# Reworked short-convolution row layout and deeper filter pipeline, with the filter energy sums accumulated in DRAM

A Trainium2 kernel in Tile, reviewed for correctness before it was run.

## The reference

~~~python
import math
import jax, jax.numpy as jnp
from jax import lax
import numpy as np
D_MODEL = 1024
BATCH = 1
SEQ = 2048
DEPTH = 1
A_WIDTH = D_MODEL // 2
A_GROUPS = 8
A_GROUP_DIM = A_WIDTH // A_GROUPS
CHUNK = 128
B_WIDTH = D_MODEL // 2
HYENA_ORDER = 2
SHORT_CONV = 3
FILTER_EMB = 33
FILTER_HIDDEN = 64
N_DIRS = 2
DECAY_TARGET = 1e-2
FAST_DECAY_PCT = 0.3
SLOW_DECAY_PCT = 1.5
DECAY_SHIFT = 0.05
N_BRANCHES = 2
D_FF = 4 * D_MODEL
EPS = 1e-6
IN_COLS = 2 * A_WIDTH + (HYENA_ORDER + 1) * B_WIDTH + N_BRANCHES * D_MODEL
kernel_name = "hybrid_gmlp_hyena_encoder_block"
def rmsnorm(x, g):
    xf = x.astype(jnp.float32)
    r = xf * lax.rsqrt(jnp.mean(xf * xf, axis=-1, keepdims=True) + EPS)
    return (r * g.astype(jnp.float32)).astype(x.dtype)
def layernorm(x, g):
    xf = x.astype(jnp.float32)
    mu = jnp.mean(xf, axis=-1, keepdims=True)
    var = jnp.mean(jnp.square(xf - mu), axis=-1, keepdims=True)
    return ((xf - mu) * lax.rsqrt(var + EPS) * g.astype(jnp.float32)).astype(x.dtype)
def spatial_gating(z, v_gain, w_s, b_s):
    u, v = jnp.split(z, 2, axis=-1)
    v = layernorm(v, v_gain)
    bsz, L, _ = v.shape
    vc = v.reshape(bsz, L // CHUNK, CHUNK, A_GROUPS, A_GROUP_DIM)
    s = jnp.einsum('gts,bcsgd->bctgd', w_s, vc) + b_s.T[None, None, :, :, None]
    return u * s.reshape(bsz, L, A_WIDTH)
def short_conv(z, w, b):
    L = z.shape[1]
    half = SHORT_CONV // 2
    zp = jnp.pad(z, ((0, 0), (half, half), (0, 0)))
    return sum(zp[:, k:k + L] * w[k] for k in range(SHORT_CONV)) + b
def hyena_filters(L, w1, b1, f1, w2, b2, f2, w3):
    f32 = jnp.float32
    t = jnp.linspace(0.0, 1.0, L, dtype=f32)[:, None]
    bands = (FILTER_EMB - 1) // 2
    w = 2.0 * math.pi * jnp.arange(L, dtype=f32)[:, None] / L
    fr = jnp.linspace(1e-4, bands - 1, bands, dtype=f32)[None, :]
    feats = jnp.concatenate([t, jnp.cos(fr * w), -jnp.sin(fr * w)], axis=-1)
    h = jnp.sin(f1.astype(f32) * (feats @ w1.astype(f32) + b1.astype(f32)))
    h = jnp.sin(f2.astype(f32) * (h @ w2.astype(f32) + b2.astype(f32)))
    h = (h @ w3.astype(f32)).reshape(L, HYENA_ORDER, N_DIRS, B_WIDTH)
    max_decay = math.log(DECAY_TARGET) / FAST_DECAY_PCT
    min_decay = math.log(DECAY_TARGET) / SLOW_DECAY_PCT
    deltas = jnp.abs(jnp.linspace(min_decay, max_decay, B_WIDTH, dtype=f32))
    decay = jnp.exp(-t[:, :, None, None] * deltas)
    h = h * (decay + DECAY_SHIFT)
    return h * lax.rsqrt(jnp.sum(h * h, axis=(0, 2), keepdims=True) + EPS)
def bidir_fft_conv(z, h_fwd, h_bwd, skip):
    L, C = h_fwd.shape
    k = jnp.concatenate([h_fwd.at[0].add(h_bwd[0]),
                         jnp.zeros((1, C), jnp.float32),
                         h_bwd[:0:-1]], axis=0)
    kf = jnp.fft.rfft(k, axis=0)
    zf32 = z.astype(jnp.float32)
    zf = jnp.fft.rfft(zf32, n=2 * L, axis=1)
    y = jnp.fft.irfft(zf * kf[None], n=2 * L, axis=1)[:, :L]
    return (y + zf32 * skip.astype(jnp.float32)).astype(z.dtype)
def hyena_mixer(p, conv_w, conv_b, w1, b1, f1, w2, b2, f2, w3, skip):
    L = p.shape[1]
    pc = short_conv(p, conv_w, conv_b)
    x1, x2, v = jnp.split(pc, HYENA_ORDER + 1, axis=-1)
    filt = hyena_filters(L, w1, b1, f1, w2, b2, f2, w3)
    z = v
    z = x1 * bidir_fft_conv(z, filt[:, 0, 0], filt[:, 0, 1], skip[0])
    z = x2 * bidir_fft_conv(z, filt[:, 1, 0], filt[:, 1, 1], skip[1])
    return z
def setup_inputs(seed: int = 0) -> dict:
    key = jax.random.key(seed)
    ks = jax.random.split(key, 32)
    nrm = lambda k, s, sc: jax.random.normal(k, s, jnp.float32) * sc
    gain = lambda k, s: 1.0 + 0.02 * jax.random.normal(k, s, jnp.float32)
    Dp = DEPTH
    return {
        "x": nrm(ks[0], (BATCH, SEQ, D_MODEL), 1.0),
        "g_pre_mix": gain(ks[1], (Dp, D_MODEL)),
        "w_in": nrm(ks[2], (Dp, D_MODEL, IN_COLS), D_MODEL ** -0.5),
        "a_v_gain": gain(ks[3], (Dp, A_WIDTH)),
        "a_w_s": nrm(ks[4], (Dp, A_GROUPS, CHUNK, CHUNK), CHUNK ** -0.5),
        "a_b_s": gain(ks[5], (Dp, A_GROUPS, CHUNK)),
        "w_out_a": nrm(ks[6], (Dp, A_WIDTH, D_MODEL), A_WIDTH ** -0.5),
        "b_conv_w": nrm(ks[7], (Dp, SHORT_CONV, (HYENA_ORDER + 1) * B_WIDTH), SHORT_CONV ** -0.5),
        "b_conv_b": nrm(ks[8], (Dp, (HYENA_ORDER + 1) * B_WIDTH), 0.02),
        "b_filt_w1": nrm(ks[9], (Dp, FILTER_EMB, FILTER_HIDDEN), FILTER_EMB ** -0.5),
        "b_filt_b1": nrm(ks[10], (Dp, FILTER_HIDDEN), 0.02),
        "b_filt_f1": gain(ks[11], (Dp, FILTER_HIDDEN)),
        "b_filt_w2": nrm(ks[12], (Dp, FILTER_HIDDEN, FILTER_HIDDEN), FILTER_HIDDEN ** -0.5),
        "b_filt_b2": nrm(ks[13], (Dp, FILTER_HIDDEN), 0.02),
        "b_filt_f2": gain(ks[14], (Dp, FILTER_HIDDEN)),
        "b_filt_w3": nrm(ks[15], (Dp, FILTER_HIDDEN, HYENA_ORDER * N_DIRS * B_WIDTH), FILTER_HIDDEN ** -0.5),
        "b_skip": nrm(ks[16], (Dp, HYENA_ORDER, B_WIDTH), 1.0),
        "w_out_b": nrm(ks[17], (Dp, B_WIDTH, D_MODEL), B_WIDTH ** -0.5),
        "w_o": nrm(ks[18], (Dp, D_MODEL, D_MODEL), D_MODEL ** -0.5),
        "g_post_mix": gain(ks[19], (Dp, D_MODEL)),
        "g_pre_ffn": gain(ks[20], (Dp, D_MODEL)),
        "w_ff1": nrm(ks[21], (Dp, D_MODEL, D_FF), D_MODEL ** -0.5),
        "w_ff2": nrm(ks[22], (Dp, D_FF, D_MODEL), D_FF ** -0.5),
        "g_post_ffn": gain(ks[23], (Dp, D_MODEL)),
    }
def reference(x, g_pre_mix, w_in, a_v_gain, a_w_s, a_b_s, w_out_a, b_conv_w, b_conv_b,
              b_filt_w1, b_filt_b1, b_filt_f1, b_filt_w2, b_filt_b2, b_filt_f2, b_filt_w3,
              b_skip, w_out_b, w_o, g_post_mix, g_pre_ffn, w_ff1, w_ff2, g_post_ffn):
    h = x
    split_a = 2 * A_WIDTH
    split_b = split_a + (HYENA_ORDER + 1) * B_WIDTH
    for i in range(DEPTH):
        xn = rmsnorm(h, g_pre_mix[i])
        p = jnp.einsum('bld,dc->blc', xn, w_in[i])
        p_a, p_b, p_g = p[..., :split_a], p[..., split_a:split_b], p[..., split_b:]
        y_a = spatial_gating(jax.nn.gelu(p_a), a_v_gain[i], a_w_s[i], a_b_s[i])
        y_a = jnp.einsum('blc,cd->bld', y_a, w_out_a[i])
        y_b = hyena_mixer(p_b, b_conv_w[i], b_conv_b[i], b_filt_w1[i], b_filt_b1[i],
                          b_filt_f1[i], b_filt_w2[i], b_filt_b2[i], b_filt_f2[i],
                          b_filt_w3[i], b_skip[i])
        y_b = jnp.einsum('blc,cd->bld', y_b, w_out_b[i])
        g_a, g_b = jnp.split(jax.nn.sigmoid(p_g), N_BRANCHES, axis=-1)
        m = jnp.einsum('bld,de->ble', g_a * y_a + g_b * y_b, w_o[i])
        h = h + rmsnorm(m, g_post_mix[i])
        hn = rmsnorm(h, g_pre_ffn[i])
        f = jnp.square(jax.nn.relu(jnp.einsum('bld,df->blf', hn, w_ff1[i])))
        f = jnp.einsum('blf,fd->bld', f, w_ff2[i])
        h = h + rmsnorm(f, g_post_ffn[i])
    return h
_first_inputs = setup_inputs
def setup_inputs(seed=0):
    import zlib
    import numpy as np
    out = dict(_first_inputs(seed))
    spreads = {}
    factors = {'a_v_gain': 33.195,
     'a_b_s': 30.065,
     'b_filt_f1': 6.13,
     'b_filt_f2': 16.889,
     'g_post_mix': 3.784,
     'g_pre_ffn': 14.055,
     'g_post_ffn': 18.381,
     'b_conv_b': 4.674}
    for name, (base, spread) in spreads.items():
        noise = np.random.default_rng([zlib.crc32(name.encode()), seed]).standard_normal(out[name].shape)
        drawn = base * np.exp(spread * noise) if base else spread * noise
        out[name] = __import__('jax').numpy.asarray(drawn.astype(out[name].dtype))
    for name, factor in factors.items():
        out[name] = (out[name] * factor).astype(out[name].dtype)
    return out
_drawn_inputs = setup_inputs
def setup_inputs(seed=0):
    import zlib
    import numpy as np
    out = dict(_drawn_inputs(seed))
    spreads = {}
    factors = {'a_v_gain': 13.457,
     'a_b_s': 13.405,
     'b_conv_b': 17.233,
     'b_filt_f2': 14.733,
     'g_post_ffn': 8.603,
     'b_filt_b2': 2.824}
    for name, (base, spread) in spreads.items():
        noise = np.random.default_rng([zlib.crc32(name.encode()), seed]).standard_normal(out[name].shape)
        drawn = base * np.exp(spread * noise) if base else spread * noise
        out[name] = __import__('jax').numpy.asarray(drawn.astype(out[name].dtype))
    for name, factor in factors.items():
        out[name] = (out[name] * factor).astype(out[name].dtype)
    return out
~~~

## The kernel before

This version passed the check below.

Parts that the change does not touch are left out, as marked.

~~~python
import concourse.bass as bass
import concourse.tile as tile
from concourse import mybir
from concourse.masks import make_identity
from contextlib import ExitStack
F32 = mybir.dt.float32
F32R = mybir.dt.float32r
BF16 = mybir.dt.bfloat16
I32 = mybir.dt.int32
AF = mybir.ActivationFunctionType
OP = mybir.AluOpType
PSUM = bass.MemoryType.PSUM
DRAM = bass.MemoryType.DRAM
T, D, CB, FF = 2048, 1024, 512, 4096
Q = 512
EPS = 1e-6
TWO_PI_A = 6.28125
TWO_PI_B = 0.0019350051879882812
TWO_PI_C = 3.0199159819567529e-07
ROUND = 12582912.0
UNIT = 5.2
W_LEAD, W_MLP, W_FILTER, W_STAGE1, W_BLOCK, W_BACK0, W_BACK1 = 25.5, 8.25, 5.8, 2.69, 4.32, 6.17, 5.39
class Kernel:
    def __init__(self, tc, io):
        self.tc, self.nc, self.io = tc, tc.nc, io
    def split(self, hi, lo, src, hi_eng="act", lo_eng="dve"):
        nc = self.nc
        if hi_eng == "act":
            nc.scalar.copy(hi, src)
        elif hi_eng == "pool":
            nc.gpsimd.tensor_copy(hi, src)
        else:
            nc.vector.tensor_copy(hi, src)
        e = nc.gpsimd if lo_eng == "pool" else nc.vector
        e.tensor_tensor(lo, src, hi.bitcast(F32), op=OP.subtract)
    def mm3(self, ps, a, b, start, stop, **kw):
        mm = self.nc.tensor.matmul
        mm(ps, a[0], b[0], start=start, stop=False, **kw)
        mm(ps, a[0], b[1], start=False, stop=False, **kw)
        mm(ps, a[1], b[0], start=False, stop=stop, **kw)
    def rsqrt(self, pool, a, n, tag):
        v = self.nc.vector
        y = pool.tile([128, n], F32, name=tag + "_y")
        t = pool.tile([128, n], F32, name=tag + "_t")
        v.tensor_scalar(t.bitcast(I32), a.bitcast(I32), 1, None, op0=OP.arith_shift_right)
        v.tensor_scalar(y.bitcast(I32), t.bitcast(I32), -1.0, float(0x5f3759df), op0=OP.mult, op1=OP.add)
        if n == 1:
            h = pool.tile([128, 1], F32, name=tag + "_h")
# ... lines 49 to 57 left out
    def rstd(self, pool, ss, n, count, tag):
        a = pool.tile([128, n], F32, name=tag + "_a")
        self.nc.vector.tensor_scalar(a, ss, 1.0 / count, EPS, op0=OP.mult, op1=OP.add)
        return self.rsqrt(pool, a, n, tag)
    def load_rows(self, src):
        xs = []
        for i in range(4):
            x = self.xp.tile([128, D], F32, name="nt_x")
            self.nc.sync.dma_start(x, src[i * 128:(i + 1) * 128, :])
            xs.append(x)
        return xs
    def rms(self, xs, single):
        n = 1 if single else 4
        ss = [self.small.tile([128, n], F32, name=f"nt_s{i}") for i in range(4 // n)]
        col = lambda a, i: a[i] if single else a[0][:, i:i + 1]
        for i, x in enumerate(xs):
            j = self.junk.tile([128, D], BF16, name="nt_j")
            self.nc.scalar.activation(j, x, AF.Square, accum_out=col(ss, i))
        r = [self.rstd(self.small, s, n, D, f"nt{i}") for i, s in enumerate(ss)]
        return [col(r, i) for i in range(4)]
    def norm_rows(self, src):
        xs = self.load_rows(src)
        for x, r in zip(xs, self.rms(xs, False)):
            self.nc.vector.tensor_scalar(x, x, r, None, op0=OP.mult)
        return xs
    def norm_t(self, xs, gain, hi, lo, k):
        nc = self.nc
        p = self.ps.tile([128, Q], F32, name="ta")
        for i in range(4):
            nc.tensor.transpose(p[:, i * 128:(i + 1) * 128], xs[i][:, k * 128:(k + 1) * 128], self.ident)
        nc.scalar.activation(hi[:, k, :], p, AF.Copy, scale=gain[:, k:k + 1])
        nc.vector.scalar_tensor_tensor(lo[:, k, :], p, gain[:, k:k + 1], hi[:, k, :].bitcast(F32),
                                       op0=OP.mult, op1=OP.subtract)
    def row_scale(self, q, single=False):
        nc = self.nc
        xs = self.load_rows(self.rows(q))
        d = self.junk.tile([128, Q], F32, name="nt_d", bufs=2)
# ... lines 95 to 98 left out
    def load_xt(self, q, tiles=None):
        xt = []
        for i in range(4):
            t = tiles[i] if tiles else self.xp.tile([128, D], F32, name="nt_x")
            self.nc.sync.dma_start(t.rearrange("p (k n) -> p k n", k=2), self.io["xt"][q][:, 2 * i:2 * i + 2, :])
            xt.append(t)
            yield xt
    def scale_t(self, xt, rb, gain, hi, lo, k):
        nc = self.nc
        v = xt[k // 2][:, Q * (k % 2):Q * (k % 2) + Q]
        nc.vector.scalar_tensor_tensor(v, v, gain[:, k:k + 1], rb, op0=OP.mult, op1=OP.mult)
        self.split(hi[:, k, :], lo[:, k, :], v)
    def rows(self, q):
        return self.io["x"][q * Q:(q + 1) * Q, :]
    def xtiles(self, pool):
        return pool.tile([128, 8, Q], F32R, name="xh"), pool.tile([128, 8, Q], F32R, name="xl")
    def weights(self, raws, sps, srcs, tag="w", ahead=2, raw_bufs=2, first=None, queue=None, late=0):
# ... lines 116 to 120 left out
        def cut(n, sh):
            sp = sps[n % len(sps)]
            return sp.tile(sh, F32R, name=tag + "_hi"), sp.tile(sh, F32R, name=tag + "_lo")
        def stream():
            for i in range(len(srcs)):
                while len(raw) < min(i + 1 + ahead, len(srcs)):
                    ap, shape = srcs[len(raw)]
                    t = raws[len(raw) % len(raws)].tile(shape, F32, name=tag + "_raw", bufs=raw_bufs)
                    n = len(raw)
                    (nc.sync if n < late else nc.gpsimd if n == late > 0 else queue or nc.sync).dma_start(t, ap)
                    raw.append(t)
                    while len(done) < min(len(raw) - ahead + 1, len(srcs)):
                        n = len(done)
                        sh = srcs[n][1]
                        h = cut(n, sh)
                        self.split(h[0], h[1], raw[n], *(["act", "pool"] if n < late else []))
                        done.append(h)
                while len(done) < min(i + 2, len(srcs)):
                    n = len(done)
                    sh = srcs[n][1]
                    h = cut(n, sh)
                    self.split(h[0], h[1], raw[n], *(["act", "pool"] if n < late else []))
                    done.append(h)
                yield done[i]
        return stream()
    def gemm_t(self, w, x, kn):
        p = self.ps.tile([128, Q], F32, name="mm", bufs=self.mm_bufs)
# ... lines 148 to 150 left out
    def build(self):
        tc = self.tc
        with ExitStack() as st:
            E = lambda name, bufs, **kw: st.enter_context(tc.tile_pool(name=name, bufs=bufs, **kw))
# ... lines 155 to 164 left out
    def prologue(self):
        nc, io, c, d = self.nc, self.io, self.cst, self.dram
        self.ident = c.tile([128, 128], F32, name="ident")
        make_identity(nc, self.ident)
        self.ones = c.tile([128, 128], F32, name="one")
        nc.vector.memset(self.ones, 1.0)
        def load(name, shape, src=None):
            t = c.tile(shape, F32, name=name)
            nc.sync.dma_start(t, io[name] if src is None else src)
            return t
        self.gpm = load("gpm", [128, 8])
        self.gpf = load("gpf", [128, 8])
        dt = lambda name, shape, t=F32: d.tile(shape, t, name=name)
        self.pd = [dt(f"pd{c}", [128, 1024]) for c in range(12)]
        self.cvd = [dt(f"cv{i}", [16, 128, 4, 128]) for i in range(3)]
        self.z1d = [dt(f"z1d{j}", [128, 4, 128]) for j in range(16)]
        self.z2d = dt("z2d", [4, 128, 2, 32, 32])
        self.sk = [dt(f"sk{o}", [128, 32, 2, 512]) for o in range(2)]
        self.sf = [dt(f"sf{o}", [128, 32, 2, 512]) for o in range(2)]
        self.sg = [dt(f"sg{o}", [128, 32, 512]) for o in range(2)]
        self.xnd = [[dt(f"xnd{q}{i}", [128, 8, Q]) for i in range(2)] for q in range(2)]
        self.mad = [dt(f"mad{q}", [128, 8, Q]) for q in range(4)]
        self.gbd = [dt(f"gbd{q}", [128, 8, Q]) for q in range(4)]
        self.hd = [dt(f"hd{q}", [Q, D]) for q in range(4)]
        self.xtd = [[dt(f"xt{p}{i}", [128, 4, Q]) for i in range(7)] for p in range(2)]
        self.sd = [[[dt(f"sd{p}{c}{i}", [128, 4, Q]) for i in range(7)] for c in range(4)] for p in range(2)]
    def interleave(self, chain, filler, lead=0.0):
        debt = lead
# ... lines 193 to 200 left out
    def phase12(self, st):
        nc, tc, io = self.nc, self.tc, self.io
        E = lambda name, bufs, **kw: st.enter_context(tc.tile_pool(name=name, bufs=bufs, **kw))
# ... lines 204 to 215 left out
        self.win = self.weights(self.wraw, self.wsp, [(io["win"][c], [128, 8, 128]) for c in cols], queue=nc.scalar,
                                late=2)
        self.x = [None] * 4
        with ExitStack() as s1:
            F = lambda name, bufs, **kw: s1.enter_context(tc.tile_pool(name=name, bufs=bufs, **kw))
            self.xp = F("xp", 4)
            self.junk = F("junk", 1)
            self.f1 = F("f1", 1)
            self.f2 = F("f2", 2)
            self.cvp = F("cvp", 1)
            self.interleave(self.filters(), self.gen_b(order), W_LEAD)
        with ExitStack() as s2:
            F = lambda name, bufs, **kw: s2.enter_context(
                tc.tile_pool(name=name, bufs=bufs, reuse_waits="tile", **kw))
# ... lines 230 to 236 left out
    def mat_tiles(self, cst):
        t = lambda name, shape, dt=F32: cst.tile(shape, dt, name=name)
        self.cw, self.cb = t("cw", [128, 12, 3]), t("cb", [128, 12])
        self.skip, self.gv, self.rn = t("skip", [128, 2, 4]), t("gv", [128, 4]), t("rn", [128, 2, 4])
        self.mats = t("mat_h", [128, 6, 128], F32R), t("mat_l", [128, 6, 128], F32R)
# ... lines 242 to 244 left out
    def load_small(self):
        for name in ("cw", "cb", "skip", "gv"):
            self.nc.sync.dma_start(getattr(self, name), self.io[name])
    def spatial_mats(self):
        nc, io, cst = self.nc, self.io, self.c2
        self.ws = cst.tile([128, 8, 128], F32R, name="ws_h"), cst.tile([128, 8, 128], F32R, name="ws_l")
        raw = self.abv.tile([128, 8, 128], F32, name="a_v")
        nc.sync.dma_start(raw, io["ws"])
        self.split(self.ws[0], self.ws[1], raw)
        self.bs = cst.tile([128, 4, 128], F32, name="bs")
        b = io["bs"]
        for h in range(2):
            src = bass.AP(tensor=b.tensor, offset=b.offset + h * 128, ap=[[0, 64], [256, 4], [1, 128]])
            nc.sync.dma_start(self.bs[64 * h:64 * h + 64], src)
    def units_b(self, order, half):
        if half == 1:
# ... lines 261 to 265 left out
    def gen_b(self, order):
        nc, io = self.nc, self.io
        late = []
        def flush():
            while late:
                late.pop(0)()
        rb = {}
        def norm(q, ks):
            if q not in rb:
                rb[q] = self.ps.tile([128, Q], F32, name="ta")
                nc.tensor.matmul(rb[q], self.ones, next(rs[q]), start=True, stop=True)
            for k in ks:
                self.scale_t(xt[q], rb[q], self.gpm, *self.x[q], k)
        def keep(q):
            for j in range(2):
                nc.sync.dma_start(self.xnd[q][j], self.x[q][j].bitcast(F32))
        big = [self.cvp.tile([128, T + 2], F32, name="cv_p"), self.cvp.tile([128, T], F32, name="cv_o")]
        rs = [self.row_scale(q, q < 2) for q in range(4)]
        xt = [None] * 4
        next(rs[0])
        first = self.load_xt(0, [big[i // 2][:, D * (i % 2):D * (i % 2) + D] for i in range(4)])
        next(first)
        w0 = next(self.win)
        for xt[0] in first:
            pass
        for half in range(2):
            units = self.units_b(order, half)
            ws, pcs = {} if half else {order[0]: w0}, {}
            for n, (c, i) in enumerate(units):
                q = 2 * half + i
                if half == 0 and n == 0:
                    self.x[0] = self.xtiles(self.xn)
                    norm(0, range(8))
                    next(rs[1])
                if half == 0 and n == 1:
                    rs[1] = iter([next(rs[1])])
                    *_, xt[1] = self.load_xt(1)
                if half == 0 and n == 2:
                    self.x[1] = self.xtiles(self.xn)
                    norm(1, range(8))
                if half == 0 and n in (6, 10):
                    keep({6: 0, 10: 1}[n])
                if half == 1 and n == 1:
                    self.x[3] = self.xtiles(self.xn)
                    norm(3, range(8))
                if c not in ws:
                    ws[c] = next(self.win)
                    if half == 1:
                        pcs[c] = self.cvp.tile([128, T + 2], F32, name="cv_p")
                        nc.vector.memset(pcs[c][:, 0:1], 0.0)
                        nc.vector.memset(pcs[c][:, T + 1:T + 2], 0.0)
                        nc.sync.dma_start(pcs[c][:, 1:1025], self.pd[c])
                p = self.gemm_t(ws[c], self.x[q], 8)
                flush()
                if half == 0:
                    late.append(lambda p=p, c=c, i=i: self.keep_half(p, c, i))
                    if n == len(units) - 6:
                        next(rs[2])
                        rs[2] = iter([next(rs[2])])
                        *_, xt[2] = self.load_xt(2)
                    if n == len(units) - 3:
                        self.x[2] = self.xtiles(self.xn)
                    if n >= len(units) - 3:
                        norm(2, {3: range(0, 3), 2: range(3, 6), 1: range(6, 8)}[len(units) - n])
                    if n == len(units) - 1:
                        next(rs[3])
                        rs[3] = iter([next(rs[3])])
                        *_, xt[3] = self.load_xt(3)
                else:
                    late.append(lambda p=p, pc=pcs[c], i=i: nc.scalar.copy(pc[:, 1025 + Q * i:1025 + Q * i + Q], p))
                    if i == 1:
                        late.append(lambda pc=pcs[c], c=c: self.short_conv(pc, c))
                yield UNIT
        flush()
    def keep_half(self, p, c, i):
        nc = self.nc
        t = self.cvp.tile([128, Q], F32, name="cv_t", bufs=2)
        nc.scalar.copy(t, p)
        nc.sync.dma_start(self.pd[c][:, Q * i:Q * i + Q], t)
    def short_conv(self, pc, c):
        nc = self.nc
        cv = self.cvp.tile([128, T], F32, name="cv_o").rearrange("p (b a) -> p b a", a=64)
        for i in range(4):
            t = self.cvp.tile([128, Q], F32, name="cv_t", bufs=2)
            o = Q * i
            nc.scalar.activation(t, pc[:, o + 1:o + 1 + Q], AF.Identity, scale=self.cw[:, c, 1:2],
                                 bias=self.cb[:, c:c + 1])
            nc.vector.scalar_tensor_tensor(t, pc[:, o:o + Q], self.cw[:, c, 0:1], t, op0=OP.mult, op1=OP.add)
            dst = cv[:, :, 16 * i:16 * i + 16].rearrange("p b a -> p a b")
            nc.vector.scalar_tensor_tensor(dst, pc[:, o + 2:o + 2 + Q].rearrange("p (a b) -> p a b", b=32),
                                           self.cw[:, c, 2:3], t.rearrange("p (a b) -> p a b", b=32),
                                           op0=OP.mult, op1=OP.add)
        dst = self.cvd[c // 4][:, :, c % 4, :].rearrange("j p n -> p j n")
        nc.sync.dma_start(dst, cv.rearrange("p (j a) n -> p j (a n)", a=2))
    def sin_layer(self, p, b, f, out):
        nc, pool = self.nc, self.f2
        v = nc.vector
        y = pool.tile([128, Q], F32, name="f_hd")
        t = pool.tile([128, Q], F32, name="f_hd")
# ... lines 365 to 371 left out
    def ftile(self):
        return self.ps.tile([128, Q], F32, name="ft", bufs=4)
    def filters(self):
        nc, io, f1, f2 = self.nc, self.io, self.f1, self.f2
        fc = f1.tile([128, 4], F32, name="fc")
        for h in range(2):
            nc.sync.dma_start(fc[64 * h:64 * h + 64, :], io["fc"])
        w1 = f1.tile([66, 128], F32, name="fw1")
        w2 = f1.tile([128, 128], F32, name="fw2")
        nc.gpsimd.memset(w1, 0.0)
        nc.gpsimd.memset(w2, 0.0)
        for h in range(2):
            nc.sync.dma_start(w1[33 * h:33 * h + 33, 64 * h:64 * h + 64], io["fw1"])
            nc.sync.dma_start(w2[64 * h:64 * h + 64, 64 * h:64 * h + 64], io["fw2"])
        w3 = f1.tile([128, 2, 512], F32R, name="fw3_h"), f1.tile([128, 2, 512], F32R, name="fw3_l")
        for o in range(2):
            raw = f2.tile([128, 512], F32, name="fs", bufs=2)
            nc.sync.dma_start(raw, io["fw3"][:, o, :])
            self.split(w3[0][:, o, :], w3[1][:, o, :], raw)
        for i, name in enumerate(("e2", "e20", "er0", "ei0", "ei", "eib0")):
            raw = f2.tile([128, 2, 128], F32, name="df_r", bufs=1)
            nc.sync.dma_start(raw[:, 0, :], io[name])
            self.split(*self.M[name], raw[:, 0, :])
        gs = [[f1.tile([128, 4, 128], F32R, name=f"gs{i}{s}") for s in "hl"] for i in range(2)]
        for pair in gs:
            for g in pair:
                nc.gpsimd.memset(g[0:64, :, 64:128].bitcast(F32), 0.0)
                nc.gpsimd.memset(g[64:128, :, 0:64].bitcast(F32), 0.0)
        sq = f1.tile([128, 2, 512], F32, name="sq")
        nc.gpsimd.memset(sq, 0.0)
        g2 = f1.tile([128, T], F32, name="g2")
        h1 = {}
        for i in range(5):
            if i > 0:
                p = self.ftile()
                nc.tensor.matmul(p, w2, h1.pop(i - 1), start=True, stop=True)
                self.sin_layer(p, fc[:, 2:3], fc[:, 3:4], g2[:, (i - 1) * Q:i * Q])
            if i < 4:
                ft = f2.tile([66, Q], F32, name="f_h2", bufs=1)
                nc.sync.dma_start(ft, io["ft"][:, i * Q:(i + 1) * Q])
                p = self.ftile()
                nc.tensor.matmul(p, w1, ft, start=True, stop=True)
                h1[i] = f2.tile([128, Q], F32, name="fs", bufs=2)
                self.sin_layer(p, fc[:, 0:1], fc[:, 1:2], h1[i])
            if i == 1:
                self.load_small()
            yield W_MLP
        dec, df, pend = {}, {}, []
        def load(m):
            if m % 2 == 0:
                raw = f2.tile([128, 2, 128], F32, name="df_r", bufs=1)
                nc.sync.dma_start(raw, io["df"][:, m:m + 2, :])
                df[m // 2] = f2.tile([128, 2, 128], F32R, name="df_h"), f2.tile([128, 2, 128], F32R, name="df_l")
                self.split(*df[m // 2], raw)
            dec[m] = f2.tile([128, 512], F32, name="dec", bufs=3)
            nc.sync.dma_start(dec[m], io["dec"][m])
        def spread(i):
            for h in range(2):
                r = slice(64 * h, 64 * h + 64)
                self.split(gs[i % 2][0][r, :, r], gs[i % 2][1][r, :, r],
                           g2[r, 256 * i:256 * i + 256].rearrange("p (m n) -> p m n", n=64))
        def second(m, o, x):
            p = self.ftile()
            d = df[m // 2]
            self.mm3(p, (d[0][:, m % 2, :], d[1][:, m % 2, :]), x, True, True)
            s = f2.tile([128, 2, 512], F32R, name="f_s")
            self.split(s[:, 0], s[:, 1], p)
            nc.sync.dma_start(self.sk[o][:, m], s.bitcast(F32))
        spread(0)
        load(0)
        for m in range(33):
            if m < 31:
                load(m + 1)
            if m % 4 == 0 and m < 28:
                spread(m // 4 + 1)
            for a in pend:
                second(*a)
            pend = []
            if m == 32:
                break
            g = gs[(m // 4) % 2]
            for o in range(2):
                p = self.ftile()
                self.mm3(p, (g[0][:, m % 4, :], g[1][:, m % 4, :]), (w3[0][:, o, :], w3[1][:, o, :]), True, True)
                hd = f2.tile([128, 512], F32, name="f_hd")
                nc.vector.tensor_tensor(hd, p, dec[m], op=OP.mult)
                x = f2.tile([128, 512], F32R, name="f_hh"), f2.tile([128, 512], F32R, name="f_hl")
                self.split(*x, hd)
                h2 = f2.tile([128, 512], F32, name="f_h2", bufs=1)
                nc.scalar.activation(h2, hd, AF.Square)
                nc.gpsimd.tensor_tensor(sq[:, o, :], sq[:, o, :], h2, op=OP.add)
                pend.append((m, o, x))
            yield W_FILTER
        ones = f1.tile([128, 1], F32, name="ones")
        nc.vector.memset(ones, 1.0)
        p = self.ftile()
        for o in range(2):
            for t in range(4):
                i = o * 4 + t
                nc.tensor.matmul(p[:, i:i + 1], sq[:, o, t * 128:(t + 1) * 128], ones, start=True, stop=True)
        ss = f1.tile([128, 8], F32, name="f_ss")
        nc.vector.tensor_scalar(ss, p[:, 0:8], EPS, None, op0=OP.add)
        r = self.rsqrt(f1, ss, 8, "f")
        nc.vector.tensor_copy(self.rn.rearrange("p o t -> p (o t)"), r)
        yield 0.0
# ... lines 477 to 480 left out
    def gen_fft(self):
        nc, z = self.nc, self.z
        late = []
        def flush():
            while late:
                late.pop(0)()
        def tile(name, bufs, dt=F32):
            return z.tile([128, 512], dt, name=name, bufs=bufs)
        def pair():
            return z.tile([128, 2, 512], F32R, name="z_x", bufs=4)
        dzs, dzr = {}, {}
        dzl = [z.tile([128, 2, 128], F32R, name=f"dz_l{i}", bufs=1) for i in range(2)]
        for t in dzl:
            nc.gpsimd.memset(t[64:128].bitcast(F32), 0.0)
        def dz_load(n):
            if n < 32:
                dzr[n] = z.tile([128, 2, 128], F32, name="dz_r", bufs=2)
                nc.sync.dma_start(dzr[n], self.io["dz"][:, 2 * (n % 16):2 * (n % 16) + 2, :])
        def dz_cut(n):
            if n < 32:
                raw = dzr.pop(n)
                d = z.tile([128, 2, 128], F32R, name="dz_h", bufs=2), dzl[n % 2]
                nc.scalar.copy(d[0], raw)
                nc.vector.tensor_tensor(d[1][0:64], raw[0:64], d[0][0:64].bitcast(F32), op=OP.subtract)
                dzs[n] = d
        def turn(zi):
            p = self.ftile()
            for t in range(4):
                nc.tensor.transpose(p[:, t * 128:(t + 1) * 128], zi[:, t * 128:(t + 1) * 128], self.ident)
            x = tile("z_h", 2, F32R), tile("z_l", 2, F32R)
            for a in range(2):
                r = slice(64 * a, 64 * a + 64)
                nc.scalar.copy(x[a][0:64], p[r])
                nc.vector.tensor_tensor(x[a][64:128], p[r], x[a][0:64].bitcast(F32), op=OP.subtract)
            return x
        def stage1(o, j, x):
            d = dzs.pop(16 * o + j)
            for a in range(2):
                s = pair()
                p = self.ftile()
                nc.tensor.matmul(p, d[0][:, a, :], x[a], start=True, stop=False)
                nc.tensor.matmul(p, d[1][:, a, :], x[a], start=False, stop=True)
                self.split(s[:, 0], s[:, 1], p)
                late.append(lambda s=s, a=a: nc.sync.dma_start(self.sf[o][:, 2 * j + a], s.bitcast(F32)))
        dz_load(0)
        zin = {}
# ... lines 527 to 533 left out
        for j in range(17):
# ... lines 535 to 541 left out
            if j < 16:
                x = turn(zin.pop(j))
            yield W_STAGE1
        flush()
        yield 2 * UNIT
        for o in range(2):
# ... lines 548 to 555 left out
            old = None
            def back(b, yy):
                p = self.ftile()
                self.mm3(p, self.M["eib0" if b == 0 else "ei"], yy, True, True)
                g = tile("z_k", 3)
                nc.scalar.copy(g, p)
                late.append(lambda: nc.sync.dma_start(self.block(self.sg[o], b), g))
            for b in range(32):
                flush()
                x, k = [(t[:, 0], t[:, 1]) for t in raws.pop(b)]
                p = self.ftile()
                self.mm3(p, self.M["e20" if b == 0 else "e2"], x, True, True)
                kr = tile("z_kr", 2)
                if b == 0:
                    pr, pi = self.ftile(), self.ftile()
                    self.mm3(pr, self.M["er0"], k, True, True)
                    self.mm3(pi, self.M["ei0"], k, True, True)
                    nc.scalar.copy(kr, pr)
                else:
                    pi = self.ftile()
                    self.mm3(pi, self.M["e2"], k, True, True)
                    nc.scalar.copy(kr[0:64], pi[0:64])
                    nc.scalar.copy(kr[64:128], pi[0:64])
                sw = tile("z_y", 3)
                nc.scalar.activation(sw[0:64], p[64:128], AF.Copy, scale=-1.0)
                nc.scalar.copy(sw[64:128], p[0:64])
                y = tile("z_y", 3)
                nc.vector.tensor_tensor(y, p, kr, op=OP.mult)
# ... lines 584 to 590 left out
                if b > 0:
                    back(b - 1, old)
                old = yy
                yield W_BLOCK / 2
            back(31, old)
            flush()
            yield 2 * UNIT
            gs, ins = {}, {}
            def fetch2(j):
                if j >= 16:
                    return
                gs[j] = z.tile([128, 2, 512], F32, name="z_x", bufs=4)
                nc.sync.dma_start(gs[j], self.sg[o][:, 2 * j:2 * j + 2, :])
                di = z.tile([128, 2, 64], F32, name="z_di")
# ... lines 605 to 613 left out
            for j in range(18 if o == 0 else 16):
                flush()
                fetch2(j + 1)
                if o == 0:
# ... lines 618 to 620 left out
                    if j >= 2:
                        stage1(1, j - 2, x.pop(j - 2))
                    if 1 <= j <= 16:
                        x[j - 1] = turn(zo.pop(j - 1))
                if j < 16:
                    g = gs.pop(j)
                    di, zi, xi = ins.pop(j)
                    p = self.ftile()
                    pv = p.rearrange("p (t n) -> p t n", t=4)
                    for a in range(2):
                        for t in range(4):
                            nc.tensor.matmul(pv[:, t, 64 * a:64 * a + 64], g[:, a, t * 128:(t + 1) * 128],
                                             di[:, a, :], start=True, stop=True)
                    v4 = lambda t: t.rearrange("p (t n) -> p t n", t=4)
                    y = tile("z_y", 3)
                    nc.vector.tensor_tensor(v4(y), pv, self.rn[:, o, :, None].to_broadcast([128, 4, 128]), op=OP.mult)
                    nc.gpsimd.tensor_tensor(v4(zi), v4(zi), self.skip[:, o, :, None].to_broadcast([128, 4, 128]),
                                            op=OP.mult)
                    nc.vector.tensor_tensor(y, y, zi, op=OP.add)
# ... lines 640 to 656 left out
    def gen_a(self):
# ... lines 658 to 664 left out
        def gate_b(p, t, q):
            g = ab.tile([128, Q], F32, name="a_g", bufs=2)
# ... lines 667 to 671 left out
        for half in (1, 0):
            qs = 2 * half, 2 * half + 1
            for qi, q in enumerate(qs):
                x = self.x[q]
                u, y = {}, [[None] * 4, [None] * 4]
                v = self.abv.tile([128, 4, Q], F32, name="a_v")
                for t in range(8):
                    p = self.gemm_t(next(self.win), x, 8)
                    flush()
                    if t < 4:
                        u[t] = ab.tile([128, Q], F32, name="a_y", bufs=9)
# ... lines 683 to 700 left out
                for t in range(8):
                    p = self.gemm_t(next(self.win), x, 8)
                    flush()
                    g = ab.tile([128, Q], F32, name="a_g", bufs=2)
                    nc.scalar.activation(g, p, AF.Sigmoid)
                    wa = next(woa)
                    p2 = self.ps.tile([128, Q], F32, name="mm", bufs=self.mm_bufs)
# ... lines 708 to 716 left out
    def spatial(self, u, v, y):
        nc, ab, abv = self.nc, self.ab1, self.abv
        n = {}
        for c in range(5):
            if c < 4:
                toks = slice(c * 128, (c + 1) * 128)
                p = self.ps.tile([128, Q], F32, name="ta")
                for t in range(4):
                    nc.tensor.transpose(p[:, t * 128:(t + 1) * 128], v[:, t, toks], self.ident)
                st = self.small.tile([128, 6], F32, name="a_st")
                nc.vector.bn_stats(st, p)
                mv = self.small.tile([128, 2], F32, name="a_mv")
                nc.vector.bn_aggr(mv, st)
                a = self.small.tile([128, 1], F32, name="a_va")
                nc.vector.tensor_scalar(a, mv[:, 1:2], EPS, None, op0=OP.add)
                r = self.rsqrt(self.small, a, 1, "a")
                f = abv.tile([128, 512], F32, name="a_n", bufs=1)
                nc.vector.tensor_scalar(f, p, mv[:, 0:1], r, op0=OP.subtract, op1=OP.mult)
                n[c] = abv.tile([128, 512], F32R, name="a_nh", bufs=2), abv.tile([128, 512], F32R, name="a_nl", bufs=2)
                self.split(*n[c], f)
            if c > 0:
                toks = slice((c - 1) * 128, c * 128)
                nh, nl = n.pop(c - 1)
                for t2 in range(2):
                    p = self.ps.tile([128, 2, 256], F32, name="ta")
# ... lines 742 to 755 left out
        for t in range(4):
            nc.gpsimd.tensor_tensor(u[t], v[:, t, :], u[t], op=OP.mult)
            for i in range(2):
                y[i][t] = ab.tile([128, Q], F32R, name="a_y", bufs=9)
# ... lines 760 to 762 left out
    def bcast(self, pool, name):
        src = self.io[name]
        t = pool.tile([128, D], F32, name=name)
        self.nc.sync.dma_start(t, bass.AP(tensor=src.tensor, offset=src.offset, ap=[[0, 128], [1, D]]))
        return t
    def merge(self, st3):
        nc, tc, io = self.nc, self.tc, self.io
        st, top = ExitStack(), ExitStack()
        E = lambda name, bufs, **kw: st.enter_context(
            tc.tile_pool(name=name, bufs=bufs, reuse_waits="tile", **kw))
        B = 256
        T2 = lambda name, bufs: top.enter_context(tc.tile_pool(name=name, bufs=bufs, reuse_waits="tile"))
        B = 256
# ... lines 776 to 780 left out
        wo = [c.tile([128, 8, D], F32R, name="wo_" + s) for s in "hl"]
# ... lines 782 to 789 left out
        def project(b):
            q, h = b // 2, b % 2
            if b % 4 == 0:
                zrs.append(zrp.tile([128, 4, 32, 32], F32, name="zr"))
# ... lines 794 to 796 left out
            z = [z2.tile([128, 4, B], F32R, name="zq_" + s) for s in "hl"]
# ... lines 798 to 801 left out
            mt = mts[b] = [mtp.tile([128, 8, B], F32R, name="mt_" + s) for s in "hl"]
            yield
            for t2 in range(4):
                if t2 % 2 == 0:
                    ma = z2.tile([128, 4, B], F32, name="ma")
                    gb = z2.tile([128, 4, B], F32, name="gb")
# ... lines 808 to 810 left out
                p = self.ps.tile([128, 2, B], F32, name="mm", bufs=self.mm_bufs)
# ... lines 812 to 826 left out
        for k in range(8):
            raw = mp.tile([128, D], F32, name="mx", bufs=3)
# ... lines 829 to 831 left out
        def rows_in(b, i, x, bt):
            j = mp.tile([128, D], BF16, name="mo_j", bufs=1)
            s = self.small.tile([128, 1], F32, name="mx_s")
            nc.scalar.activation(j, x, AF.Square, accum_out=s)
            r = self.rstd(self.small, s, 1, D, "mx")
            xs = xp.tile([128, D], F32, name="mx_n")
            nc.vector.tensor_scalar(xs, x, r, None, op0=OP.mult)
            def turn(j):
                p = self.ps.tile([128, Q], F32, name="ta")
# ... lines 841 to 843 left out
                t = xp.tile([128, Q], F32, name=f"xb{j}{i}")
# ... lines 845 to 849 left out
        def sums(b, bt):
            self.sums(b, bt, [xp.tile([128, Q], F32, name=f"xs{n}") for n in range(3)])
        for b in range(8):
# ... lines 853 to 859 left out
            for i in range(2):
                x = mp.tile([128, D], F32, name="mx", bufs=3)
                rows = slice(b * B + i * 128, b * B + (i + 1) * 128)
                nc.sync.dma_start(x, io["x"][rows, :])
                ss = self.small.tile([128, 2], F32, name="mo_ss")
                ps = []
                for e in range(2):
                    p = self.ps.tile([128, Q], F32, name="mo", bufs=4)
# ... lines 868 to 875 left out
                    j = mp.tile([128, Q], BF16, name="mo_j", bufs=1)
# ... lines 877 to 883 left out
                s1 = self.small.tile([128, 1], F32, name="mo_s1")
                nc.vector.tensor_tensor(s1, ss[:, 0:1], ss[:, 1:2], op=OP.add)
                r = self.rstd(self.small, s1, 1, D, "mo")
                for e in range(2):
                    es = slice(e * Q, e * Q + Q)
                    m = mp.tile([128, Q], F32, name="mo_m")
# ... lines 890 to 897 left out
    AT = {1: 0, 2: 1, 6: 2, 7: 3, 5: 4, 4: 5, 3: 6}
# ... lines 899 to 912 left out
    UP = [(2 * t + z, i) for t in range(16) for i in (1, 2, 7, 6, 5, 4, 3) for z in range(2)]
    def ffn_start(self, st):
        R = lambda st, name, bufs: st.enter_context(
            self.tc.tile_pool(name=name, bufs=bufs, reuse_waits="tile", side="right"))
# ... lines 917 to 929 left out
    def xload(self, pool, p, i, queue=None):
        x = self.x[p, i] = pool.tile([128, 4, Q], F32R, name=f"xh{i}"), pool.tile([128, 4, Q], F32R, name=f"xl{i}")
# ... lines 932 to 936 left out
    def load8(self, src, shape, queue=None):
        t = self.raw8.tile(shape, F32, name="raw8")
# ... lines 939 to 951 left out
    def left(self, s):
# ... lines 953 to 955 left out
        def cut(src):
            h = self.fs.tile([128, 4, 128], F32R, name="s_h"), self.fs.tile([128, 4, 128], F32R, name="s_l")
# ... lines 958 to 970 left out
    def ffn(self, st):
        L = lambda st, name, bufs, **kw: st.enter_context(
            self.tc.tile_pool(name=name, bufs=bufs, reuse_waits="tile", **kw))
# ... lines 974 to 980 left out
    def bank(self):
        return self.ps.tile([128, Q], F32, name="mm")
    def up(self, E):
# ... lines 984 to 987 left out
        lr = lr_st.enter_context(self.tc.tile_pool(name="lr", bufs=1, reuse_waits="tile"))
        bank = self.bank
        row = lambda: rp.tile([128, Q], F32, name="r")
# ... lines 991 to 993 left out
        for i in order[1:]:
            self.xload(pool(i), 0, i, nc.gpsimd)
        def square(c, src=None):
            nc.scalar.activation(c, c if src is None else src, AF.Relu)
            nc.scalar.activation(c, c, AF.Square)
        def put(s, i, t):
            nc.sync.dma_start(self.sd[s // 16][(s % 16) // 4][self.AT[i]][:, s % 4, :], t)
        def last_rows():
            raw = lr.tile([128, 2, D], F32, name="lr_x")
            nc.sync.dma_start(raw, self.hd[3][256:512, :].rearrange("(i p) d -> p i d", p=128))
            yield
            bt, s = {}, self.small.tile([128, 2], F32, name="lr_s")
# ... lines 1006 to 1013 left out
            for j in range(2):
                for i in range(2):
# ... lines 1016 to 1019 left out
                    bt[j, i] = lr.tile([128, Q], F32, name=f"lr{j}{i}")
# ... lines 1021 to 1099 left out
    def sides(self, pool, n):
        return pool.tile([128, 4, Q], F32R, name=f"xh{n}"), pool.tile([128, 4, Q], F32R, name=f"xl{n}")
# ... lines 1102 to 1106 left out
    def down(self, E):
# ... lines 1108 to 1111 left out
        acc = E("acc", 1).tile([128, 5, 4, Q], F32, name="acc")
# ... lines 1113 to 1117 left out
        def load_s(k):
            if 0 < k < len(steps):
                c, n = steps[k]
                l = self.x2p.tile([128, 4, Q], F32R, name="xl2") if k % 3 == 0 else \
                    sp.tile([128, 4, Q], F32R, name=f"sl{k % 3}")
                nc.sync.dma_start(l.bitcast(F32), self.sd[c // 4][c % 4][self.AT[order[n]]])
                sl[k] = l
        def load_w(c, j, e):
            if c < 8:
                w[c, j, e] = wr.tile([128, 4, Q], F32, name="wr")
                nc.sync.dma_start(w[c, j, e], io["wf2"][c % 4, j, e])
        def cut(k):
# ... lines 1130 to 1133 left out
            s = self.x2p.tile([128, 4, Q], F32R, name="xh2") if k % 2 == 0 else sp.tile([128, 4, Q], F32R, name="sh1")
# ... lines 1135 to 1193 left out
    def halfway(self, acc, gpo, i, r):
        nc = self.nc
        ss = self.small.tile([128, 2], F32, name=f"pn_h{i}{r}", bufs=1)
# ... lines 1197 to 1199 left out
        j = self.junk.tile([128, Q], BF16, name="pn_j")
# ... lines 1201 to 1205 left out
    def finish(self, acc, gpo, g, i, rs, tail):
# ... lines 1207 to 1210 left out
        s1 = self.small.tile([128, n], F32, name=f"pn_s{n}")
        for m, r in enumerate(rs):
            ss = self.half[i, r]
            j = self.junk.tile([128, Q], BF16, name="pn_j")
# ... lines 1215 to 1232 left out
def constants():
    f8 = np.float64
    L, N = 2048, 4096
# ... lines 1236 to 1260 left out
    C, S = np.cos(ang), np.sin(ang)
# ... lines 1262 to 1362 left out
def kernel(**inputs):
# ... lines 1364 to 1367 left out
    io = {k[3:-5]: nc.dram_tensor(k, v.shape, mybir.dt.from_np(v.dtype), kind="ExternalInput").ap()
          for k, v in arrays.items()}
    io["out"] = nc.dram_tensor("out_0_dram", (T, D), F32, kind="ExternalOutput").ap()
# ... lines 1371 to 1375 left out
~~~

## The change

The short convolution now keeps its input transposed, as 32 rows of 64 with one halo row on each side. Its three taps then read whole contiguous rows and write straight into the output tile, instead of scattering through a strided destination. In the filter generator the second DFT stage runs three products behind the first, with a third buffer for the split operands. The running sums of squares move to DRAM through accumulating DMAs, which frees their SBUF and takes the adds off GpSimd.

~~~diff
--- before.py
+++ after.py
@@ -181,8 +181,9 @@
         self.z2d = dt("z2d", [4, 128, 2, 32, 32])
         self.sk = [dt(f"sk{o}", [128, 32, 2, 512]) for o in range(2)]
         self.sf = [dt(f"sf{o}", [128, 32, 2, 512]) for o in range(2)]
         self.sg = [dt(f"sg{o}", [128, 32, 512]) for o in range(2)]
+        self.sqd = [dt(f"sqd{o}", [128, 512]) for o in range(2)]
         self.xnd = [[dt(f"xnd{q}{i}", [128, 8, Q]) for i in range(2)] for q in range(2)]
         self.mad = [dt(f"mad{q}", [128, 8, Q]) for q in range(4)]
         self.gbd = [dt(f"gbd{q}", [128, 8, Q]) for q in range(4)]
         self.hd = [dt(f"hd{q}", [Q, D]) for q in range(4)]
@@ -268,9 +269,9 @@
         late = []
         def flush():
             while late:
                 late.pop(0)()
-        rb = {}
+        rb, back = {}, []
         def norm(q, ks):
             if q not in rb:
                 rb[q] = self.ps.tile([128, Q], F32, name="ta")
                 nc.tensor.matmul(rb[q], self.ones, next(rs[q]), start=True, stop=True)
@@ -278,9 +279,9 @@
                 self.scale_t(xt[q], rb[q], self.gpm, *self.x[q], k)
         def keep(q):
             for j in range(2):
                 nc.sync.dma_start(self.xnd[q][j], self.x[q][j].bitcast(F32))
-        big = [self.cvp.tile([128, T + 2], F32, name="cv_p"), self.cvp.tile([128, T], F32, name="cv_o")]
+        big = [self.cvp.tile([128, 34 * 64], F32, name="cv_p"), self.cvp.tile([128, T], F32, name="cv_o")]
         rs = [self.row_scale(q, q < 2) for q in range(4)]
         xt = [None] * 4
         next(rs[0])
         first = self.load_xt(0, [big[i // 2][:, D * (i % 2):D * (i % 2) + D] for i in range(4)])
@@ -310,12 +311,15 @@
                     norm(3, range(8))
                 if c not in ws:
                     ws[c] = next(self.win)
                     if half == 1:
-                        pcs[c] = self.cvp.tile([128, T + 2], F32, name="cv_p")
-                        nc.vector.memset(pcs[c][:, 0:1], 0.0)
-                        nc.vector.memset(pcs[c][:, T + 1:T + 2], 0.0)
-                        nc.sync.dma_start(pcs[c][:, 1:1025], self.pd[c])
+                        pcs[c] = self.cvp.tile([128, 34 * 64], F32, name="cv_p").rearrange("p (b a) -> p b a", a=64)
+                        nc.vector.memset(pcs[c][:, 0, 0:1], 0.0)
+                        nc.vector.memset(pcs[c][:, 33, 63:64], 0.0)
+                        for j in range(2):
+                            t = self.cvp.tile([128, Q], F32, name="cv_t", bufs=2)
+                            nc.sync.dma_start(t, self.pd[c][:, Q * j:Q * j + Q])
+                            back.append(lambda t=t, pc=pcs[c], j=j: self.to_rows(pc, j, t))
                 p = self.gemm_t(ws[c], self.x[q], 8)
                 flush()
                 if half == 0:
                     late.append(lambda p=p, c=c, i=i: self.keep_half(p, c, i))
@@ -331,9 +335,11 @@
                         next(rs[3])
                         rs[3] = iter([next(rs[3])])
                         *_, xt[3] = self.load_xt(3)
                 else:
-                    late.append(lambda p=p, pc=pcs[c], i=i: nc.scalar.copy(pc[:, 1025 + Q * i:1025 + Q * i + Q], p))
+                    late.append(lambda p=p, pc=pcs[c], i=i: self.to_rows(pc, 2 + i, p))
+                    late.extend(back)
+                    back.clear()
                     if i == 1:
                         late.append(lambda pc=pcs[c], c=c: self.short_conv(pc, c))
                 yield UNIT
         flush()
@@ -341,21 +347,22 @@
         nc = self.nc
         t = self.cvp.tile([128, Q], F32, name="cv_t", bufs=2)
         nc.scalar.copy(t, p)
         nc.sync.dma_start(self.pd[c][:, Q * i:Q * i + Q], t)
+    def to_rows(self, pc, q, src):
+        self.nc.scalar.copy(pc[:, 1:33, 16 * q:16 * q + 16].rearrange("p b a -> p a b"),
+                            src.rearrange("p (a b) -> p a b", b=32))
     def short_conv(self, pc, c):
         nc = self.nc
+        nc.scalar.copy(pc[:, 0, 1:64], pc[:, 32, 0:63])
+        nc.scalar.copy(pc[:, 33, 0:63], pc[:, 1, 1:64])
         cv = self.cvp.tile([128, T], F32, name="cv_o").rearrange("p (b a) -> p b a", a=64)
-        for i in range(4):
-            t = self.cvp.tile([128, Q], F32, name="cv_t", bufs=2)
-            o = Q * i
-            nc.scalar.activation(t, pc[:, o + 1:o + 1 + Q], AF.Identity, scale=self.cw[:, c, 1:2],
-                                 bias=self.cb[:, c:c + 1])
-            nc.vector.scalar_tensor_tensor(t, pc[:, o:o + Q], self.cw[:, c, 0:1], t, op0=OP.mult, op1=OP.add)
-            dst = cv[:, :, 16 * i:16 * i + 16].rearrange("p b a -> p a b")
-            nc.vector.scalar_tensor_tensor(dst, pc[:, o + 2:o + 2 + Q].rearrange("p (a b) -> p a b", b=32),
-                                           self.cw[:, c, 2:3], t.rearrange("p (a b) -> p a b", b=32),
-                                           op0=OP.mult, op1=OP.add)
+        for i in range(2):
+            t = cv[:, 16 * i:16 * i + 16]
+            r = lambda k: pc[:, 16 * i + k:16 * i + k + 16]
+            nc.scalar.activation(t, r(1), AF.Identity, scale=self.cw[:, c, 1:2], bias=self.cb[:, c:c + 1])
+            for k in (0, 2):
+                nc.vector.scalar_tensor_tensor(t, r(k), self.cw[:, c, k:k + 1], t, op0=OP.mult, op1=OP.add)
         dst = self.cvd[c // 4][:, :, c % 4, :].rearrange("j p n -> p j n")
         nc.sync.dma_start(dst, cv.rearrange("p (j a) n -> p j (a n)", a=2))
     def sin_layer(self, p, b, f, out):
         nc, pool = self.nc, self.f2
@@ -384,9 +391,9 @@
             nc.sync.dma_start(w1[33 * h:33 * h + 33, 64 * h:64 * h + 64], io["fw1"])
             nc.sync.dma_start(w2[64 * h:64 * h + 64, 64 * h:64 * h + 64], io["fw2"])
         w3 = f1.tile([128, 2, 512], F32R, name="fw3_h"), f1.tile([128, 2, 512], F32R, name="fw3_l")
         for o in range(2):
-            raw = f2.tile([128, 512], F32, name="fs", bufs=2)
+            raw = f2.tile([128, 512], F32, name="fs", bufs=3)
             nc.sync.dma_start(raw, io["fw3"][:, o, :])
             self.split(w3[0][:, o, :], w3[1][:, o, :], raw)
         for i, name in enumerate(("e2", "e20", "er0", "ei0", "ei", "eib0")):
             raw = f2.tile([128, 2, 128], F32, name="df_r", bufs=1)
@@ -396,23 +403,21 @@
         for pair in gs:
             for g in pair:
                 nc.gpsimd.memset(g[0:64, :, 64:128].bitcast(F32), 0.0)
                 nc.gpsimd.memset(g[64:128, :, 0:64].bitcast(F32), 0.0)
-        sq = f1.tile([128, 2, 512], F32, name="sq")
-        nc.gpsimd.memset(sq, 0.0)
         g2 = f1.tile([128, T], F32, name="g2")
         h1 = {}
         for i in range(5):
             if i > 0:
                 p = self.ftile()
                 nc.tensor.matmul(p, w2, h1.pop(i - 1), start=True, stop=True)
                 self.sin_layer(p, fc[:, 2:3], fc[:, 3:4], g2[:, (i - 1) * Q:i * Q])
             if i < 4:
-                ft = f2.tile([66, Q], F32, name="f_h2", bufs=1)
+                ft = f2.tile([66, Q], F32, name="fs", bufs=3)
                 nc.sync.dma_start(ft, io["ft"][:, i * Q:(i + 1) * Q])
                 p = self.ftile()
                 nc.tensor.matmul(p, w1, ft, start=True, stop=True)
-                h1[i] = f2.tile([128, Q], F32, name="fs", bufs=2)
+                h1[i] = f2.tile([128, Q], F32, name="fs", bufs=3)
                 self.sin_layer(p, fc[:, 0:1], fc[:, 1:2], h1[i])
             if i == 1:
                 self.load_small()
             yield W_MLP
@@ -439,37 +444,40 @@
             nc.sync.dma_start(self.sk[o][:, m], s.bitcast(F32))
         spread(0)
         load(0)
         for m in range(33):
-            if m < 31:
-                load(m + 1)
-            if m % 4 == 0 and m < 28:
-                spread(m // 4 + 1)
-            for a in pend:
-                second(*a)
-            pend = []
-            if m == 32:
-                break
             g = gs[(m // 4) % 2]
             for o in range(2):
+                if len(pend) > 2 or m == 32 and pend:
+                    second(*pend.pop(0))
+                if o == 0 and m < 31:
+                    load(m + 1)
+                if o == 0 and m % 4 == 0 and m < 28:
+                    spread(m // 4 + 1)
+                if m == 32:
+                    continue
                 p = self.ftile()
                 self.mm3(p, (g[0][:, m % 4, :], g[1][:, m % 4, :]), (w3[0][:, o, :], w3[1][:, o, :]), True, True)
                 hd = f2.tile([128, 512], F32, name="f_hd")
                 nc.vector.tensor_tensor(hd, p, dec[m], op=OP.mult)
-                x = f2.tile([128, 512], F32R, name="f_hh"), f2.tile([128, 512], F32R, name="f_hl")
+                x = [f2.tile([128, 512], F32R, name="f_h" + i, bufs=3) for i in "hl"]
                 self.split(*x, hd)
-                h2 = f2.tile([128, 512], F32, name="f_h2", bufs=1)
+                h2 = f2.tile([128, 512], F32, name="fs", bufs=3)
                 nc.scalar.activation(h2, hd, AF.Square)
-                nc.gpsimd.tensor_tensor(sq[:, o, :], sq[:, o, :], h2, op=OP.add)
+                nc.gpsimd.dma_start(self.sqd[o], h2, **({"accum_op": OP.add} if m else {}))
                 pend.append((m, o, x))
             yield W_FILTER
+        second(*pend.pop(0))
+        sq = [f2.tile([128, 512], F32, name="fs", bufs=3) for o in range(2)]
+        for o in range(2):
+            nc.sync.dma_start(sq[o], self.sqd[o])
         ones = f1.tile([128, 1], F32, name="ones")
         nc.vector.memset(ones, 1.0)
         p = self.ftile()
         for o in range(2):
             for t in range(4):
                 i = o * 4 + t
-                nc.tensor.matmul(p[:, i:i + 1], sq[:, o, t * 128:(t + 1) * 128], ones, start=True, stop=True)
+                nc.tensor.matmul(p[:, i:i + 1], sq[o][:, t * 128:(t + 1) * 128], ones, start=True, stop=True)
         ss = f1.tile([128, 8], F32, name="f_ss")
         nc.vector.tensor_scalar(ss, p[:, 0:8], EPS, None, op0=OP.add)
         r = self.rsqrt(f1, ss, 8, "f")
         nc.vector.tensor_copy(self.rn.rearrange("p o t -> p (o t)"), r)
~~~

## The check

The check is the build for the chip, then a run in the instruction-level simulator with its race detector on. The run must end, and the outputs must be finite and agree with the reference within bounds. The ways it can end:

A. it passes
B. a data race: two accesses to the same memory (SBUF, PSUM or DRAM) that nothing orders, a PSUM bank conflict among them
C. a semaphore race: a wait that different increments can meet, or an increment or clear that is not ordered with a wait and can change what the wait sees
D. deadlock or hang: instructions wait on each other for ever, whether the build finds the cycle, the simulator stops, or the run times out
E. NaN or inf turns up in an output or on the way
F. wrong values: finite, but they differ from the reference by more than the check allows
G. a read of memory that was never written or still holds another tile's data, or an access out of bounds
H. the build refuses the kernel: no space, an operand or instruction that the hardware rules do not allow, or a check of the builder such as low-precision accumulation
I. the chip stops the program with an error

## The review, before the run

**Filter pipeline counts.** `pend` grows to 3 by m=1, o=0. From then on each step pops one entry through `if len(pend) > 2` and appends one. After m=31 it holds 3; m=32 pops two, and the trailing `second(*pend.pop(0))` takes the last. That makes 64 products and 64 seconds. When a new `x` is written, two older ones are still pending, so `bufs=3` on `f_hh` and `f_hl` is exactly enough.

**`df` tiles (2 slots).** At odd m, o=0, the pop issues (m-2, 1) before `load(m + 1)` writes a new `df` pair. The slot reclaimed is that of m-3 and m-2, whose last reader has just been issued. The remaining entries belong to m-1, which is the other pair. The order of pop before load is necessary here, and the code has it. `dec` has 3 slots and two are live. The `gs` rewrite at m%4==0 touches the half last read at m-1.

**Tag `fs`, 3 slots.** It serves `raw`, `ft`, `h1`, `h2` and `sq`, all declared with `bufs=3`. In the MLP loop the matmul that reads `h1.pop(i - 1)` precedes the next `ft`, so at most two are live. Each `h2` is freed when its DMA completes. The final two `sq` tiles fit.

**`sqd` in DRAM.** m=0 is a plain write, so no unwritten bytes are read. Every later DMA covers the whole [128, 512] tile, so each conflicts write-after-write with the one before it and Tile must make Pool wait. The final sync load is read-after-write on a tracked DRAM tile. Accumulation is issued from GpSimd, where the Trainium skill's "DMA: Bandwidth & Descriptors" page places it. Data is fp32 on both sides. The remaining doubt is whether Tile emits a real semaphore wait between two accumulates. That page says queue order alone would not suffice.

**Convolution layout.** `to_rows` puts t = 32a+b at `pc[:, b+1, a]`. For b=0 the left neighbour is t = 32(a-1)+31, which is row 32, column a-1; `pc[:, 0, 1:64]` from `pc[:, 32, 0:63]` gives that. For b=31 the right neighbour is row 1, column a+1, copied to row 33. The corners (0,0) and (33,63) are memset to zero. Quarters 0 and 1 come from `pd`, 2 and 3 from PSUM, so every element read is written. `r(0)`, `r(1)` and `r(2)` match taps 0, 1 and 2, and the sum order is unchanged. Output `cv[b, a]` and its store keep the old meaning. Both `cv_p` users have 2176 columns, and the prefetch views reach only 2048.

**`cv_t` and `cv_p` slots across units.** At a new c, the memset of `pcs[c]` is traced before `flush()` runs the previous `short_conv`. The earlier version had this same inversion with one slot and built.

The new inversion comes at the first unit of half 1. The two `cv_t` loads take both slots before the last `keep_half` is flushed, so that copy waits for `to_rows(pc, 0, t)`. That in turn needs its `cv_p` slot, the load of an earlier `pd[c]`, and at worst the first half-1 gemm. None of these needs the stalled copy, provided `mm` has at least two banks. Other ready ACT work may pass the stalled copy, so there is no cycle. After that, loads follow the `to_rows` that free their slots.

**Closures.** `t`, `pc`, `j`, `p` and `i` are bound as defaults. `back` is emptied into `late` after the row copy and before `short_conv` is appended.

**PSUM.** The four `ft` banks see the same number of tiles, each read before reuse.

**Space.** `sq` returns 4096 B, the third `f_hh` and `f_hl` take 4096 B, and `f_h2` merges into `fs` evenly. `cv_p` grows by 504 B. The net is about half a KiB more per partition in a phase that looks nearly full. The pool sizes are in omitted lines, so this cannot be closed exactly.

**Least trusted place:** the SBUF margin, then the ordering of the accumulating DMAs.

A 0.80, B 0.04, C 0.01, D 0.04, E 0.01, F 0.02, G 0.01, H 0.06, I 0.01

Forecast: A

## The result

The version passed the check. It also gave the right result on a Trainium2 chip.

## Which parts matter

Each of these was run through the same check:

- the change without its part at lines 282 to 317 (from `big = [self.cvp.tile([128, T + 2], F32, name="cv_p"), self.cvp.tile([1`) of the kernel before: was refused by the build ("IndexError: too many indices for AP: access pattern is 2-dimensional, but 3 were indexed /   line 320, in gen_b: flush() /   line 272, in flush: late.pop(0)()")
- the change without its part at lines 410 to 414 (from `ft = f2.tile([66, Q], F32, name="f_h2", bufs=1)`) of the kernel before: was refused by the build ("AssertionError: In a pool, same tags must have the same bufs, align_bytes and offset, but bufs 2 != 3 or align_bytes 32 != 32 or offset None != None for fs /   line 161, in build: self.phase12(st1) /   line 227, in phase12: self.interleave(self.filters(), self.gen_b(order), W_LEAD)")

## Why

The version passed the check and gave the right result on a Trainium2 chip. What follows is why the risky places hold. Slips named here are not run unless a run is cited.

**Accumulation in DRAM.** At m = 0, `**({"accum_op": OP.add} if m else {})` is a plain write, so no add starts from unwritten bytes. Each later DMA writes the whole of `self.sqd[o]`, so it conflicts with the one before it and Tile must order the two. The last load, `nc.sync.dma_start(sq[o], self.sqd[o])`, reads that same tracked tile. The race detector accepted this. Without the `if m`, the first add would read DRAM that was never written.

**Deferred second stage.** Number the products n = 2m + o, from 0 to 63. Step 3 is the first to pop, and it pops product 0; step n pops product n - 3. Each new `f_hh`/`f_hl` pair then needs the slot of product n - 3, whose reader has just been issued, so three slots suffice. After step 63, products 61, 62 and 63 remain. Trip m = 32 issues 61 and 62, and the trailing `second(*pend.pop(0))` issues 63. Without that line `sk[1][:, 31]` would never be stored.

**`df` pairs.** At odd m from 3 to 29, step 2m pops product 2m - 3, which is (m - 2, 1). That is the last reader of the pair that `load(m + 1)` replaces. Both remaining products belong to m - 1, which is in the other pair.

**Row layout.** `to_rows` puts token 32a + b at row b + 1, column a. Row 0 is row 32 shifted right by one column, so its entry a is token 32a - 1. Row 33 is row 1 shifted left, so its entry a is token 32a + 32. The corners are tokens -1 and 2048, which the two memsets set to zero. Without a memset, one tap at an end of the sequence would read bytes that were never written in that tile. Taps are added in the old order, 1, 0, 2, and `cv[b, a]` keeps its old meaning.

The run without the change to `big` and `pcs` was refused with "too many indices for AP: access pattern is 2-dimensional, but 3 were indexed". The three-dimensional view is therefore required by its users.

**Order of the row copies.** For one c, with i = 0 and then i = 1, the first unit queues quarter 2 and then, by `late.extend(back)`, quarters 0 and 1. The second unit flushes these, then queues quarter 3 and `short_conv`. All four quarters are traced before the convolution. The defaults `t=t, pc=pcs[c], j=j` matter: bound late, both copies would use j = 1 and quarter 0 would stay unwritten.

**Shared tag `fs`.** The run that kept the old `ft`/`h1` lines was refused with "same tags must have the same bufs". Every user of the tag must say `bufs=3`, and in the full change they all do.

**Not settled.** Both part runs stopped in the build, so neither tests values, ordering or slot counts. Some pool sizes, the value of `mm_bufs` and the unit order are in left-out lines. That the kernel fits is shown by the pass alone. That the first half-1 load reads a `pd[c]` already stored is shown by this pass and by that of the kernel before, which loads `pd[c]` at the same place.

## On a chip

The race detector reported no unordered accesses to `sqd`, but nothing printed shows the wait by which each accumulating DMA follows the completion of the one before it. The Trainium skill's "DMA: Bandwidth & Descriptors" page says that a write which lands between an accumulate's read and its write is lost, and that a shared queue does not order the two. The right result on a Trainium2 chip is consistent with the waits being there, but it does not prove them, since two adds to one `sqd` tile are a whole trip of m apart and could come out right by timing.

## The review in hindsight

The forecast was right. The deciding steps were the counts: 64 products against 64 seconds, three live `x` pairs against three slots, the halo rows worked out as tokens, and the plain write at m = 0 for `sqd`. The space estimate, about half a KiB more per partition, was correct arithmetic, and the build accepted it.

One claim was too strong: "The order of pop before load is necessary here, and the code has it." No run reversed that order. The review itself notes, for `cv_p`, a first write traced ahead of the previous tile's last readers with one slot, in a kernel that builds. So code order against slot order alone does not prove a deadlock; the dependencies of the stalled write have to be followed.

The review also passed over a small change of pace: trip m = 32 used to `break` before `yield W_FILTER` and now reaches it, which adds one yield. That shifts only the interleaving.

## What to carry to other kernels

When a pipeline is made deeper, number the products, find which one each step retires, and compare that with the slots of every tile the deferred work still reads; then check that the drain empties the list. When a buffer's layout changes, write one element's address as a formula and test the edges, and change every producer and consumer together, since one run here was refused for a leftover two-dimensional view. When tiles are merged under one tag, make every declaration agree on `bufs`, as the other refused run shows. When a running sum moves to accumulating DMAs, check that the first is a plain write and that each later one waits for the completion of the one before.
